# Pool-side preparation of the first one-hot rows in the expert-coefficient table phase

A Trainium2 kernel in raw Bass, reviewed for correctness before it was run.

## The reference

~~~python
import math
import jax, jax.numpy as jnp
from jax import lax
import numpy as np
D_MODEL = 1024
BATCH = 1
SEQ = 256
DEPTH = 2
N_HEADS = 8
N_KV_HEADS = 2
HEAD_DIM = 64
GQA_GROUP = N_HEADS // N_KV_HEADS
WINDOW = 128
ATTN_BLOCK = WINDOW
Q_DIM = N_HEADS * HEAD_DIM
KV_DIM = N_KV_HEADS * HEAD_DIM
N_BUCKETS = 32
MAX_DISTANCE = 128
POOL_WINDOWS = (2, 4, 8, 16)
POOL_GROUPS = 4
POOL_GROUP_DIM = 128
POOL_DIM = POOL_GROUPS * POOL_GROUP_DIM
GMLP_CHUNK = 128
GMLP_GROUPS = 4
GMLP_DIM = 512
GMLP_GROUP_DIM = GMLP_DIM // GMLP_GROUPS
N_BRANCHES = 3
GATE_DIM = N_BRANCHES * D_MODEL
SPLIT_POINTS = (Q_DIM, Q_DIM + KV_DIM, Q_DIM + 2 * KV_DIM, Q_DIM + 2 * KV_DIM + POOL_DIM, Q_DIM + 2 * KV_DIM + POOL_DIM + GMLP_DIM, Q_DIM + 2 * KV_DIM + POOL_DIM + 2 * GMLP_DIM)
IN_DIM = Q_DIM + 2 * KV_DIM + POOL_DIM + 2 * GMLP_DIM + GATE_DIM
PEER_HEADS = 8
N_KEYS = 128
N_EXPERTS = N_KEYS * N_KEYS
PEER_TOPK = 16
PEER_QDIM = 256
PEER_HALF = PEER_QDIM // 2
PEER_BLOCK = 128
EPS = 1e-6
NEG_INF = -1e30
kernel_name = "hybrid_gated_swa_pool_gmlp_peer"
def rmsnorm(x, gain):
    xf = x.astype(jnp.float32)
    y = xf * lax.rsqrt(jnp.mean(xf * xf, axis=-1, keepdims=True) + EPS)
    return (y * gain.astype(jnp.float32)).astype(x.dtype)
def t5_causal_bucket(dist):
    n = jnp.maximum(dist, 0)
    max_exact = N_BUCKETS // 2
    nf = jnp.maximum(n, 1).astype(jnp.float32)
    large = max_exact + (jnp.log(nf / max_exact) / math.log(MAX_DISTANCE / max_exact) * (N_BUCKETS - max_exact)).astype(jnp.int32)
    large = jnp.minimum(large, N_BUCKETS - 1)
    return jnp.where(n < max_exact, n, large)
def sliding_window_attention(q, k, v, sinks, rel_bias):
    B, S, _ = q.shape
    nb = S // ATTN_BLOCK
    q = q.reshape(B, nb, ATTN_BLOCK, N_KV_HEADS, GQA_GROUP, HEAD_DIM)
    k = k.reshape(B, nb, ATTN_BLOCK, N_KV_HEADS, HEAD_DIM)
    v = v.reshape(B, nb, ATTN_BLOCK, N_KV_HEADS, HEAD_DIM)
    def with_prev(t):
        prev = jnp.pad(t, ((0, 0), (1, 0), (0, 0), (0, 0), (0, 0)))[:, :-1]
        return jnp.concatenate([prev, t], axis=2)
    kk, vv = with_prev(k), with_prev(v)
    logits = jnp.einsum('bnqhgd,bnshd->bnhgqs', q, kk).astype(jnp.float32) * (HEAD_DIM ** -0.5)
    qi = jnp.arange(ATTN_BLOCK)[:, None]
    kj = jnp.arange(2 * ATTN_BLOCK)[None, :]
    dist = qi + ATTN_BLOCK - kj
    band = (dist >= 0) & (dist < WINDOW)
    bias = rel_bias[t5_causal_bucket(dist)].astype(jnp.float32)
    bias = bias.transpose(2, 0, 1).reshape(N_KV_HEADS, GQA_GROUP, ATTN_BLOCK, 2 * ATTN_BLOCK)
    before_start = (jnp.arange(nb) == 0)[:, None, None] & (kj < ATTN_BLOCK)[None]
    mask = band[None] & ~before_start
    logits = jnp.where(mask[None, :, None, None], logits + bias, NEG_INF)
    sink = sinks.astype(jnp.float32).reshape(N_KV_HEADS, GQA_GROUP)[:, :, None, None]
    m = jnp.maximum(jnp.max(logits, axis=-1, keepdims=True), sink)
    p = jnp.exp(logits - m)
    p = p / (jnp.sum(p, axis=-1, keepdims=True) + jnp.exp(sink - m))
    out = jnp.einsum('bnhgqs,bnshd->bnqhgd', p.astype(v.dtype), vv)
    return out.reshape(B, S, Q_DIM)
def multiscale_pool(z, w_pool, pool_scale):
    B, S, _ = z.shape
    zg = z.astype(jnp.float32).reshape(B, S, POOL_GROUPS, POOL_GROUP_DIM)
    csum = jnp.cumsum(zg, axis=1)
    count = jnp.arange(1, S + 1, dtype=jnp.float32)
    outs = []
    for gi, w in enumerate(POOL_WINDOWS):
        c = csum[:, :, gi]
        lagged = jnp.pad(c, ((0, 0), (w, 0), (0, 0)))[:, :S]
        mean = (c - lagged) / jnp.minimum(count, float(w))[None, :, None]
        outs.append(mean - zg[:, :, gi])
    d = jnp.stack(outs, axis=2).astype(z.dtype)
    y = jnp.einsum('bsgc,gcd->bsgd', d, w_pool)
    return y.reshape(B, S, POOL_DIM) * pool_scale
def chunked_spatial_gating(u, v, v_gain, w_s, b_s):
    B, S, _ = u.shape
    u = jax.nn.gelu(u)
    v = rmsnorm(jax.nn.gelu(v), v_gain)
    nc = S // GMLP_CHUNK
    v = v.reshape(B, nc, GMLP_CHUNK, GMLP_GROUPS, GMLP_GROUP_DIM)
    causal = jnp.tril(jnp.ones((GMLP_CHUNK, GMLP_CHUNK), dtype=bool))
    w = jnp.where(causal[None], w_s, jnp.zeros_like(w_s))
    mixed = jnp.einsum('gts,bcsgd->bctgd', w, v) + b_s.T[:, :, None]
    return u * mixed.reshape(B, S, GMLP_DIM)
def peer_ffn(h, w_query, sub_keys1, sub_keys2, expert_u, expert_v):
    B, S, D = h.shape
    tokens = h.reshape(-1, PEER_BLOCK, D)
    def block(xb):
        q = (xb @ w_query).reshape(PEER_BLOCK, PEER_HEADS, 2, PEER_HALF)
        s1 = jnp.einsum('thd,kd->thk', q[:, :, 0], sub_keys1).astype(jnp.float32)
        s2 = jnp.einsum('thd,kd->thk', q[:, :, 1], sub_keys2).astype(jnp.float32)
        v1, i1 = lax.top_k(s1, PEER_TOPK)
        v2, i2 = lax.top_k(s2, PEER_TOPK)
        cand = (v1[..., :, None] + v2[..., None, :]).reshape(PEER_BLOCK, PEER_HEADS, PEER_TOPK * PEER_TOPK)
        top, ci = lax.top_k(cand, PEER_TOPK)
        idx = jnp.take_along_axis(i1, ci // PEER_TOPK, axis=-1) * N_KEYS + jnp.take_along_axis(i2, ci % PEER_TOPK, axis=-1)
        gate = jax.nn.softmax(top, axis=-1)
        idx = idx.reshape(PEER_BLOCK, PEER_HEADS * PEER_TOPK)
        gate = gate.reshape(PEER_BLOCK, PEER_HEADS * PEER_TOPK)
        u_sel = expert_u[idx]
        act = jax.nn.gelu(jnp.einsum('td,tkd->tk', xb, u_sel).astype(jnp.float32))
        coeff = (gate * act).astype(xb.dtype)
        return jnp.einsum('tk,tkd->td', coeff, expert_v[idx])
    return lax.map(block, tokens).reshape(B, S, D)
def setup_inputs(seed: int = 0) -> dict:
    key = jax.random.key(seed)
    ks = jax.random.split(key, 24)
    f32 = jnp.float32
    L, D = DEPTH, D_MODEL
    def nrm(k, shape, scale):
        return jax.random.normal(k, shape, f32) * scale
    return {
        "x": nrm(ks[0], (BATCH, SEQ, D), 1.0),
        "rel_bias": nrm(ks[1], (N_BUCKETS, N_HEADS), 0.5),
        "final_gain": 1.0 + nrm(ks[2], (D,), 0.02),
        "attn_norm_gain": 1.0 + nrm(ks[3], (L, D), 0.02),
        "w_in": nrm(ks[4], (L, D, IN_DIM), D ** -0.5),
        "b_gate": nrm(ks[5], (L, GATE_DIM), 0.02),
        "attn_sinks": nrm(ks[6], (L, N_HEADS), 0.5),
        "w_pool": nrm(ks[7], (L, POOL_GROUPS, POOL_GROUP_DIM, POOL_GROUP_DIM), POOL_GROUP_DIM ** -0.5),
        "pool_scale": 1.0 + nrm(ks[8], (L, POOL_DIM), 0.02),
        "gmlp_v_gain": 1.0 + nrm(ks[9], (L, GMLP_DIM), 0.02),
        "w_spatial": nrm(ks[10], (L, GMLP_GROUPS, GMLP_CHUNK, GMLP_CHUNK), GMLP_CHUNK ** -0.5),
        "b_spatial": 1.0 + nrm(ks[11], (L, GMLP_GROUPS, GMLP_CHUNK), 0.02),
        "w_branch_a": nrm(ks[12], (L, Q_DIM, D), Q_DIM ** -0.5),
        "w_branch_b": nrm(ks[13], (L, POOL_DIM, D), POOL_DIM ** -0.5),
        "w_branch_c": nrm(ks[14], (L, GMLP_DIM, D), GMLP_DIM ** -0.5),
        "w_out": nrm(ks[15], (L, D, D), D ** -0.5),
        "ffn_norm_gain": 1.0 + nrm(ks[16], (L, D), 0.02),
        "peer_w_query": nrm(ks[17], (L, D, PEER_HEADS * PEER_QDIM), D ** -0.5),
        "peer_sub_keys1": nrm(ks[18], (L, N_KEYS, PEER_HALF), PEER_HALF ** -0.5),
        "peer_sub_keys2": nrm(ks[19], (L, N_KEYS, PEER_HALF), PEER_HALF ** -0.5),
        "peer_expert_u": nrm(ks[20], (L, N_EXPERTS, D), D ** -0.5),
        "peer_expert_v": nrm(ks[21], (L, N_EXPERTS, D), PEER_HEADS ** -0.5),
    }
def reference(x, rel_bias, final_gain, attn_norm_gain, w_in, b_gate, attn_sinks, w_pool, pool_scale, gmlp_v_gain, w_spatial, b_spatial, w_branch_a, w_branch_b, w_branch_c, w_out, ffn_norm_gain, peer_w_query, peer_sub_keys1, peer_sub_keys2, peer_expert_u, peer_expert_v):
    B, S, D = x.shape
    for l in range(DEPTH):
        h = rmsnorm(x, attn_norm_gain[l])
        proj = h @ w_in[l]
        q, k, v, pz, gu, gv, g = jnp.split(proj, SPLIT_POINTS, axis=-1)
        gates = jax.nn.sigmoid((g + b_gate[l]).astype(jnp.float32)).astype(x.dtype).reshape(B, S, N_BRANCHES, D)
        ya = sliding_window_attention(q, k, v, attn_sinks[l], rel_bias) @ w_branch_a[l]
        yb = multiscale_pool(pz, w_pool[l], pool_scale[l]) @ w_branch_b[l]
        yc = chunked_spatial_gating(gu, gv, gmlp_v_gain[l], w_spatial[l], b_spatial[l]) @ w_branch_c[l]
        merged = gates[:, :, 0] * ya + gates[:, :, 1] * yb + gates[:, :, 2] * yc
        x = x + merged @ w_out[l]
        h2 = rmsnorm(x, ffn_norm_gain[l])
        x = x + peer_ffn(h2, peer_w_query[l], peer_sub_keys1[l], peer_sub_keys2[l], peer_expert_u[l], peer_expert_v[l])
    return rmsnorm(x, final_gain)
_drawn_inputs = setup_inputs
def setup_inputs(seed=0):
    import zlib
    import numpy as np
    out = dict(_drawn_inputs(seed))
    spreads = {}
    factors = {'final_gain': 2.777,
     'b_gate': 2.976,
     'attn_sinks': 4.851,
     'gmlp_v_gain': 3.179,
     'b_spatial': 2.674}
    for name, (base, spread) in spreads.items():
        noise = np.random.default_rng([zlib.crc32(name.encode()), seed]).standard_normal(out[name].shape)
        drawn = base * np.exp(spread * noise) if base else spread * noise
        out[name] = __import__('jax').numpy.asarray(drawn.astype(out[name].dtype))
    for name, factor in factors.items():
        out[name] = (out[name] * factor).astype(out[name].dtype)
    return out
~~~

## The kernel before

This version passed the check below.

Parts that the change does not touch are left out, as marked.

~~~python
from contextlib import ExitStack
import numpy as np
import concourse.bass as bass
from concourse import mybir
F32 = mybir.dt.float32
F32R = mybir.dt.float32r
U32 = mybir.dt.uint32
ALU = mybir.AluOpType
ACT = mybir.ActivationFunctionType
AX = mybir.AxisListType
P = 128
D = 1024
KD = D // P
S = 256
TT = S // P
DEPTH = 2
HEADS, HD = 8, 64
QC = HEADS * HD // P
WINDOW = 128
BUCKETS, MAX_DIST = 32, 128
GROUPS = 4
POOL_WINDOWS = (2, 4, 8, 16)
PAD = 16
BR = 3
PH, TOPK, NK = 8, 16, 128
HALF_N = 512
EPS = 1e-6
NEG = -1e30
LOW = -3e38
TILE = 1024
RING = 4
STEPS = 4
T_PARAM = 0
T_Q = T_PARAM + 2
T_K = T_Q + QC
T_V = T_K + 1
T_PZ = T_V + 1
T_GU = T_PZ + GROUPS
T_GV = T_GU + GROUPS
T_MIX = T_GV + 4
MIX_HALF = BR * 6
T_WO = T_MIX + 2 * MIX_HALF
T_WQ = T_WO + 8
T_PU = T_WQ + 2 * PH
PARKED = 40
T_PV = T_PU + PARKED
T_MU = T_PV + PARKED
NT = T_PU + 2 * NK
assert T_PU % RING == 0 and PARKED % RING == 0 and NK % RING == 0 and RING == 4
MAIN = NK - PARKED
LOP = T_PV + MAIN
TERMS = ((0, 0), (0, 1), (1, 0))
C_SK = 0
C_WPOOL = C_SK + 2 * NK
C_WSP = C_WPOOL + GROUPS * P
C_AGAIN = C_WSP + GROUPS * P
C_FGAIN = C_AGAIN + KD
C_BGATE = C_FGAIN + KD
C_PSCALE = C_BGATE + BR * KD
C_VGAIN = C_PSCALE + GROUPS
C_SINK = C_VGAIN + GROUPS
C_BSP = C_SINK + HEADS
C_END = C_BSP + GROUPS * P
assert C_END <= 2 * TILE
K_ID = 0
K_IOTA = K_ID + P
K_CINV = K_IOTA + P
K_TRIL = K_CINV + GROUPS * S
K_OH = K_TRIL + P
NDIST = 2 * P + P - 1
K_END = K_OH + NDIST
PLAN = (
    [("h1T", "V")] * 4 + [("q", "A")] * 2 + [("kv", "A")] + [("lg0", "V")] * 2 + [("lg1", "V")] * 4
    + [("pz", "V")] * 2 + [("gu", "A")] * 2 + [("gv", "A")] * 2 + [("pT0", "A")] * 2 + [("pT1", "A")] * 4
    + [("attn", "A")] * 4 + [("pool", "V")] * 2 + [("gmlp", "V")] * 2
    + ([("gate", "A")] * 2 + [("branch", "V")] * 2) * (2 * BR)
    + [("wo", "V")] * 4 + [("h2T", "V")] * 4 + [("qq", "A")] * 8 + [("score", "A")] * 8 + [("sel", "A")] * 2
)
NG = len(PLAN)
NBANK = 8
NGV = sum(who == "V" for _, who in PLAN)
NGA = NG - NGV
NCHAIN = 61
NSCAL = 8
# ... lines 85 to 95 left out
def program(nc, x_in, stream, consts_in, rel_in, fgain_in, out):
    ctx = ExitStack()
    with ctx:
        def sb(name, shape, dt=F32):
            return ctx.enter_context(nc.sbuf_tensor(name, shape, dt))
        def sem(name):
            return ctx.enter_context(nc.semaphore(name))
# ... lines 103 to 113 left out
        ids = sb("ids", [P, 2 * P])
        stat = sb("stat", [P, 16])
        used = [0]
        def part(*shape, dt=F32, at=None):
# ... lines 118 to 123 left out
                v = v.bitcast(dt)
            if len(shape) == 1:
                return v
            names = [f"a{i}" for i in range(len(shape))]
            return v.rearrange(f"p ({' '.join(names)}) -> p {' '.join(names)}", **dict(zip(names[1:], shape[1:])))
        def halves_part(name, *shape):
            a = used[0]
            used[0] = a + 2 * int(np.prod(shape))
            return nc.alloc_sbuf_tensor_at(name, [P, 2, *shape], F32R, offset=area_base + 4 * a)
        gates_t = area[:, :].rearrange("p (e t) -> p e t", t=S)
        par = part(2 * TILE)
        bias_at = used[0]
        bias = part(HEADS, 2 * P)
        maps = part(GROUPS * S + P)
        mixed_h = [halves_part(f"{n}_halves", 4, S) for n in ("attn", "pool", "gmlp")]
        turned = part(4, 4, P, at=used[0])
        merged_h = halves_part("merged_halves", KD, S)
        hn_at = used[0]
        hn = part(TT, D)
        lg1 = part(HEADS, 2 * P, at=hn_at)
        qT_at = used[0]
        qT = part(QC, S)
        kT = part(S)
        v_tok = part(TT, P)
        lg0 = part(HEADS, P)
        pT0 = part(HEADS, P)
        pT1 = part(HEADS * 2, P, at=bias_at)
        attnT = part(QC, S, at=qT_at)
        zp = part(GROUPS, PAD + S)
        pooled_at = used[0]
        win = [part(GROUPS, PAD + S) for _ in POOL_WINDOWS]
        dT = part(GROUPS, S)
        poolT = part(GROUPS, S)
        uT = part(GROUPS, S)
        gv = part(TT, GROUPS * P)
        gmT = part(GROUPS, S)
        wsp = part(GROUPS, P)
        sig = part(2, 4, S, at=pooled_at)
        mergedT = part(KD, S, at=pooled_at + 2 * 4 * S)
        small = part(64)
        used_mix = used[0]
        used[0] = 2 * TILE
        qqT = part(PH, 2, S)
        used[0] = max(used[0], PARKED * S)
        row = part(TT, PH, 2, NK)
        val = part(TT, PH, 2, TOPK)
        idx = part(TT, PH, 2, TOPK, dt=U32)
        idf = part(TT, PH, 2, TOPK)
        cand = part(TT, PH, TOPK, TOPK)
        top = part(TT, PH, TOPK)
        ci = part(TT, PH, TOPK, dt=U32)
        ca = part(TT, PH, TOPK, dt=U32)
        cb = part(TT, PH, TOPK, dt=U32)
        caf = part(TT, PH, TOPK)
        cbf = part(TT, PH, TOPK)
        eq = part(PH, TOPK, TOPK)
        sel = part(3, TT, P)
        used[0] = max(used[0], used_mix)
        assert used[0] <= S * NK, used[0]
        x_row = x[:, :, :].rearrange("p t d -> p (t d)")
        selT = x_row[:, 0:3 * S].rearrange("p (c t) -> p c t", c=3)
        onehot1 = x_row[:, 3 * S:7 * S].rearrange("p (s u k) -> p s u k", s=STEPS, u=2)
        onehot2 = nc.alloc_sbuf_tensor_at("onehot2", [P, STEPS, 2, NK], F32, offset=coef_base)
        bank = [ctx.enter_context(nc.psum_tensor(f"bank{i}", [P, HALF_N], F32)) for i in range(NBANK)]
        acc = bank[0:4]
        bank_g = bank[4:8]
        bank_u = bank[6:8]
        act_row = act[:, :, :].rearrange("p s t -> p (s t)")
        relx = act_row[0:BUCKETS + 1, 0:HEADS]
        relv = act_row[0:HEADS, HEADS:HEADS + NDIST]
        oh = area[0:BUCKETS + 1, S * NK - NDIST:S * NK]
        scratch = nc.dram_tensor("rel_scratch", (HEADS, P, NDIST), F32).ap()
        ident = ids[:, K_ID:K_ID + P]
        iota = ids[:, K_IOTA:K_IOTA + P]
        cinv = maps[:, 0:GROUPS * S].rearrange("p (g t) -> p g t", g=GROUPS)
        tril = maps[:, GROUPS * S:]
        loaded = [sem(f"loaded{i}") for i in range(RING)]
        tiles_used = sem("tiles_used")
        x_loaded = sem("x_loaded")
        consts_loaded = sem("consts_loaded")
        rel_loaded = sem("rel_loaded")
        rel_low = sem("rel_low")
        rel_product = sem("rel_product")
        rel_vector = sem("rel_vector")
        rel_written = sem("rel_written")
        bias_loaded = sem("bias_loaded")
        maps_loaded = sem("maps_loaded")
        params_ready = sem("params_ready")
        hi_done = sem("hi_done")
        lo_pool = sem("lo_pool")
        lo_vector = sem("lo_vector")
        mixed_ready = sem("mixed_ready")
        scaled = sem("scaled")
        wsp_ready = sem("wsp_ready")
        sumsq_ready = sem("sumsq_ready")
        root_ready = sem("root_ready")
        rstd_ready = sem("rstd_ready")
        hn_ready = sem("hn_ready")
        groups_done = sem("groups_done")
        taken_v = sem("taken_v")
        taken_a = sem("taken_a")
        chain = sem("chain")
        scal = sem("scal")
        max_ready = sem("max_ready")
        exp_ready = sem("exp_ready")
        probs_ready = sem("probs_ready")
        diff_ready = sem("diff_ready")
        vhat_ready = sem("vhat_ready")
        gm_ready = sem("gm_ready")
        merged_ready = sem("merged_ready")
        shifted_ready = sem("shifted_ready")
        gexp_ready = sem("gexp_ready")
        sel_ready = sem("sel_ready")
        squares_ready = sem("squares_ready")
        onehot1_ready = sem("onehot1_ready")
        onehot2_ready = sem("onehot2_ready")
        outer_done = sem("outer_done")
        table_ready = sem("table_ready")
        act_done = sem("act_done")
        parked_ready = sem("parked_ready")
        product_ready = sem("product_ready")
        coef_hi = sem("coef_hi")
        coef_ready = sem("coef_ready")
        x_updated = sem("x_updated")
        fgain_loaded = sem("fgain_loaded")
        out_ready = sem("out_ready")
        out_written = sem("out_written")
        NQ = S // 2
        block = ctx.enter_context(nc.Block())
        @block.sync
        def _(sp):
            sp.dma_start(x[:, :, :], x_in.rearrange("b (t p) d -> p (b t) d", p=P)).then_inc(x_loaded, 16)
            sp.dma_start(ids[:, :], consts_in[:, 0:2 * P]).then_inc(consts_loaded, 16)
            sp.dma_start(oh, consts_in[0:BUCKETS + 1, K_OH:K_END]).then_inc(rel_loaded, 16)
            sp.dma_start(relx[0:BUCKETS, :], rel_in).then_inc(rel_loaded, 16)
            def load(n, s, l):
                sp.dma_start(ring[:, s, :], stream[bass.ds(l * NT + n, 1)].rearrange("a p c -> (a p) c"))\
                    .then_inc(loaded[s], 16)
            with sp.Fori(0, DEPTH) as l:
                sp.wait_ge(lo_pool, l * LOP + 1)
                sp.wait_ge(lo_vector, l * NK + 1)
                for s in range(RING):
                    load(s, s, l)
                sp.wait_ge(params_ready, l + 1)
                sp.dma_start(maps, consts_in[:, K_CINV:K_OH]).then_inc(maps_loaded, 16)
                sp.wait_ge(rel_written, 16)
                sp.dma_start(bias, bass.AP(scratch.tensor, P - 1, [[NDIST - 1, P], [P * NDIST, HEADS], [1, 2 * P]]))\
                    .then_inc(bias_loaded, 16)
                with sp.Fori(1, T_PV // RING + 1) as r:
                    for s in range(RING):
                        sp.wait_ge(lo_pool, l * LOP + r * RING + (s - RING + 2))
                        load(r * RING + s, s, l)
                with sp.Fori(1, PARKED // RING + 1) as r:
                    for s in range(RING):
                        sp.wait_ge(lo_vector, l * NK + r * RING + (s - RING + 2))
                        load(r * RING + (T_PV + s), s, l)
                for s in range(RING):
                    if s in (0, 1, 3):
                        sp.wait_ge(lo_pool, l * LOP + (T_PV + 1 + (1, 2, 0, 3)[s]))
                    else:
                        sp.wait_ge(lo_vector, l * NK + (PARKED + 2))
                    load(T_MU + RING + s, s, l)
                with sp.Fori(2, 2 * MAIN // RING) as r:
                    for s in range(RING):
                        if s % 2:
                            sp.wait_ge(lo_pool, l * LOP + r * 2 + (T_PV + 1 + (s - 1) // 2))
                        else:
                            sp.wait_ge(lo_vector, l * NK + r * 2 + (PARKED - 1 + s // 2))
                        load(r * RING + (T_MU + s), s, l)
            sp.wait_ge(x_updated, 2 * DEPTH)
            sp.dma_start(ring[:, 0, :], fgain_in).then_inc(fgain_loaded, 16)
            sp.wait_ge(out_ready, TT)
            sp.dma_start(out.rearrange("b (t p) d -> p (b t) d", p=P), x[:, :, :]).then_inc(out_written, 16)
            sp.wait_ge(out_written, 16)
        @block.gpsimd
        def _(pool):
            pool.memset(relx[BUCKETS:BUCKETS + 1, :], NEG).then_inc(rel_low, 1)
            pool.wait_ge(rel_low, 1)
            pool.wait_ge(rel_vector, 1)
            pool.dma_start(scratch, relv.unsqueeze(1).to_broadcast([HEADS, P, NDIST])).then_inc(rel_written, 16)
            pool.wait_ge(consts_loaded, 16)
            pool.sem_inc(lo_pool, 1)
            def low(n, s, l):
                pool.wait_ge(hi_done, l * (NT - 2) + n - 1)
                pool.tensor_tensor(halves[:, s, 1, :], ring[:, s, :], halves[:, s, 0, :].bitcast(F32), ALU.subtract)\
                    .then_inc(lo_pool, 1)
            with pool.Fori(0, DEPTH) as l:
                pool.wait_ge(params_ready, l + 1)
                pool.sem_inc(lo_pool, 2)
                low(2, 2, l)
                low(3, 3, l)
                pool.wait_ge(maps_loaded, l * 16 + 16)
                for g in range(GROUPS):
                    i = pool.tensor_tensor(wsp[:, g, :], par[:, C_WSP + g * P:C_WSP + (g + 1) * P], tril, ALU.mult)
                i.then_inc(wsp_ready, 1)
                with pool.Fori(1, T_PV // RING) as r:
                    for s in range(RING):
                        low(r * RING + s, s, l)
                def onehots(q, s):
                    pool.wait_ge(squares_ready, l * NQ + q + 1)
                    rows = onehot1[:, s].rearrange("p u k -> p (u k)")
                    pool.tensor_scalar(rows, rows, 1.0, 1.0, ALU.min, ALU.subtract).then_inc(onehot1_ready, 1)
                with pool.Fori(0, NQ // STEPS) as j:
                    for s in range(STEPS):
                        onehots(j * STEPS + s, s)
                low(T_MU, 0, l)
                with pool.Fori(0, (MAIN - 1) // 2) as r:
                    low(r * 4 + (T_MU + 1), 1, l)
                    low(r * 4 + (T_MU + 3), 3, l)
                low(NT - 3, 1, l)
        @block.scalar
        def _(a):
            eps = stat[:, 15:16]
            def norm_sums(l, count, half):
                for t in range(TT):
                    i = a.activation(hn[:, t, :], x[:, t, :], ACT.Square, accum_out=stat[:, t:t + 1])
                    i.then_inc(scal, 1)
                a.wait_ge(scal, l * NSCAL + count + TT)
                a.activation(stat[:, 2:4], stat[:, 0:2], ACT.Sqrt, bias=eps, scale=1.0 / D).then_inc(root_ready, 1)
                a.wait_ge(rstd_ready, l * 3 + (1 if half == 0 else 3))
                for t in range(TT):
                    a.activation(hn[:, t, :], x[:, t, :], ACT.Copy, scale=stat[:, 4 + t:5 + t]).then_inc(hn_ready, 1)
            a.wait_ge(x_loaded, 16)
            a.wait_ge(chain, 1)
            with a.Fori(0, DEPTH) as l:
                g = [0]
                next_tile = [2]
                def high(n, s):
                    a.wait_ge(loaded[s], l * (16 * NT // RING) + (n - s) * (16 // RING) + 16)
                    a.activation(halves[:, s, 0, :], ring[:, s, :], ACT.Copy).then_inc(hi_done, 1)
                def high_up_to(last):
                    while next_tile[0] <= last:
                        n = next_tile[0]
                        if n >= RING:
                            a.wait_ge(tiles_used, l * NT + (n - RING + 1))
                        high(n, n % RING)
                        next_tile[0] += 1
                def group(name):
                    while PLAN[g[0]][1] != "A":
                        g[0] += 1
                    assert PLAN[g[0]][0] == name, (PLAN[g[0]], name)
                    a.wait_ge(groups_done, l * NG + (g[0] + 1))
                    g[0] += 1
                    return bank[bank_of(g[0] - 1)]
                a.wait_ge(x_updated, l * 2)
                for n in range(2):
                    a.wait_ge(loaded[n], l * (16 * NT // RING) + 16)
                    a.activation(par[:, n * TILE:(n + 1) * TILE], ring[:, n, :], ACT.Copy).then_inc(scal, 1)
                a.wait_ge(scal, l * NSCAL + 2)
                a.sem_inc(params_ready, 1)
                norm_sums(l, 2, 0)
                high_up_to(RING - 1)
                for n in range(2):
                    high_up_to(T_Q + 2 * n + 1 + 3)
                    b = group("q")
                    a.activation(qT[:, 2 * n:2 * n + 2, :], b[:, :].rearrange("p (c t) -> p c t", c=2), ACT.Copy)\
                        .then_inc(taken_a, 1)
                high_up_to(T_V + 3)
                b = group("kv")
                a.activation(kT, b[:, 0:S], ACT.Copy)
                a.activation(v_tok, b[:, S:].rearrange("p (t c) -> p t c", t=TT), ACT.Copy).then_inc(taken_a, 1)
                high_up_to(T_PZ + 3)
                for n in range(2):
                    high_up_to(T_GU + 2 * n + 1 + 3)
                    b = group("gu")
                    a.activation(uT[:, 2 * n:2 * n + 2, :], b[:, :].rearrange("p (c t) -> p c t", c=2),
                                 ACT.Gelu_apprx_tanh).then_inc(taken_a, 1)
                for t in range(TT):
                    high_up_to(T_GV + 3 + 3)
                    b = group("gv")
                    a.activation(gv[:, t, :], b[:, :], ACT.Gelu_apprx_tanh).then_inc(taken_a, 1)
                a.wait_ge(taken_a, l * NGA + 7)
                for t in range(TT):
                    a.activation(attnT[:, 2 * t:2 * t + 2, :], gv[:, t, :].rearrange("p (c t) -> p c t", c=2), ACT.Square, accum_out=stat[:, 6 + t:7 + t])\
                        .then_inc(scal, 1)
                a.wait_ge(scal, l * NSCAL + 6)
                a.activation(stat[:, 8:10], stat[:, 6:8], ACT.Sqrt, bias=eps, scale=1.0 / (GROUPS * P))\
                    .then_inc(root_ready, 1)
                for blk, lg in ((0, lg0), (1, lg1)):
                    a.wait_ge(max_ready, l * 2 + (blk + 1))
                    for h in range(HEADS):
                        a.activation(lg[:, h, :], lg[:, h, :], ACT.Exp, bias=small[:, blk * 32 + h:blk * 32 + h + 1],
                                     accum_out=small[:, blk * 32 + 16 + h:blk * 32 + 17 + h])
                    a.activation(small[:, blk * 32 + 24:blk * 32 + 32], small[:, blk * 32 + 8:blk * 32 + 16], ACT.Exp)\
                        .then_inc(exp_ready, 1)
                for n in range(2):
                    b = group("pT0")
                    a.activation(pT0[:, 4 * n:4 * n + 4, :], b[:, :].rearrange("p (c t) -> p c t", c=4), ACT.Copy)\
                        .then_inc(taken_a, 1)
                for n in range(4):
                    b = group("pT1")
                    a.activation(pT1[:, 4 * n:4 * n + 4, :], b[:, :].rearrange("p (c t) -> p c t", c=4), ACT.Copy)\
                        .then_inc(taken_a, 1)
                for c in range(QC):
                    b = group("attn")
                    a.activation(attnT[0:HD, c, :], b[0:HD, 0:S], ACT.Copy)
                    a.activation(attnT[HD:P, c, :], b[HD:P, S:], ACT.Copy).then_inc(taken_a, 1)
                for hf in range(2):
                    for br in range(BR):
                        if 3 * hf + br >= 2:
                            a.wait_ge(taken_v, l * NGV + taken_before(first("gate") + 4 * (3 * hf + br - 1))[0])
                        for n in range(2):
                            high_up_to(T_MIX + 6 * (3 * hf + br) + 2 * n + 1 + 3)
                            b = group("gate")
                            for c in range(2):
                                col = C_BGATE + br * KD + hf * 4 + 2 * n + c
                                i = a.activation(sig[:, (3 * hf + br) % 2, 2 * n + c, :], b[:, c * S:(c + 1) * S],
                                                 ACT.Sigmoid, bias=par[:, col:col + 1])
                            i.then_inc(taken_a, 1)
                high_up_to(T_WO + 7 + 3)
                a.wait_ge(x_updated, l * 2 + 1)
                norm_sums(l, 6, 1)
                for h in range(PH):
                    high_up_to(T_WQ + 2 * h + 1 + 3)
                    b = group("qq")
                    a.activation(qqT[:, h], b[:, :].rearrange("p (c t) -> p c t", c=2), ACT.Copy).then_inc(taken_a, 1)
                for n in range(8):
                    b = group("score")
                    a.activation(row[:, n // 4, 2 * (n % 4):2 * (n % 4) + 2].rearrange("p h c k -> p (h c k)"),
                                 b[:, :], ACT.Copy).then_inc(taken_a, 1)
                def gelu(o, s):
                    a.activation(o, bank_u[s][:, 0:S], ACT.Gelu_apprx_tanh).then_inc(act_done, 1)
                high_up_to(T_PU + RING - 1)
                with a.Fori(0, PARKED // RING) as r:
                    for s in range(RING):
                        a.wait_ge(tiles_used, l * NT + r * RING + (T_PU + s + 1))
                        high(r * RING + (T_PU + RING + s), s)
                        gelu(gates_t[:, bass.ds(r * RING + s, 1), :].rearrange("p e t -> p (e t)"), s % 2)
                a.wait_ge(shifted_ready, l + 1)
                a.activation(sel[:, 2], sel[:, 2], ACT.Exp).then_inc(gexp_ready, 1)
                for t in range(TT):
                    b = group("sel")
                    for c, scale in ((0, -2.0), (1, 1.0), (2, -1.0)):
                        i = a.activation(selT[:, c, t * P:(t + 1) * P], b[:, c * P:(c + 1) * P], ACT.Copy, scale=scale)
                    i.then_inc(taken_a, 1)
                a.wait_ge(taken_a, l * NGA + NGA)
                def squares(q, s, reuse):
                    if reuse:
                        a.wait_ge(outer_done, l * NQ + q - (STEPS - 1))
                    for u in range(2):
                        i = a.activation(onehot1[:, s, u, :], iota, ACT.Square, bias=selT[:, 0, bass.ds(q * 2 + u, 1)],
                                         scale=2.0)
                    i.then_inc(squares_ready, 1)
                def table(q, s):
                    a.wait_ge(outer_done, l * NQ + q + 1)
                    a.activation(gates_t[:, PARKED:, bass.ds(q * 2, 2)],
                                 bank_g[s][:, 0:2 * NK].rearrange("p (t e) -> p e t", t=2)[:, PARKED:, :], ACT.Copy)\
                        .then_inc(table_ready, 1)
                for q in range(STEPS):
                    squares(q, q, False)
                    if q >= 2:
                        table(q - 2, q - 2)
                with a.Fori(1, NQ // STEPS) as j:
                    for s in range(STEPS):
                        squares(j * STEPS + s, s, True)
                        table(j * STEPS + (s - 2), (s - 2) % STEPS)
                for q in (NQ - 2, NQ - 1):
                    table(q, q % STEPS)
                with a.Fori(0, PARKED // RING) as r:
                    for s in range(RING):
                        a.wait_ge(tiles_used, l * NT + r * RING + (T_PV + s + 1))
                        high(r * RING + (T_PV + RING + s), s)
                def main(p, s, block=None, last=False):
                    a.wait_ge(tiles_used, l * NT + p + (T_MU + 1))
                    if not last:
                        high(p + (T_MU + RING), s)
                    if block is not None:
                        k = 1 if s == 1 else 0
                        a.wait_ge(coef_ready, l * NK + block - 1)
                        gelu(act[:, k, :], k)
                main(0, 0, PARKED)
                with a.Fori(0, MAIN // 2 - 2) as r:
                    main(r * 4 + 1, 1, r * 2 + (PARKED + 1))
                    main(r * 4 + 2, 2)
                    main(r * 4 + 3, 3, r * 2 + (PARKED + 2))
                    main(r * 4 + 4, 0)
                end = 2 * MAIN - 7
                main(end, 1, NK - 3)
                main(end + 1, 2)
                main(end + 2, 3, NK - 2)
                main(end + 4, 1, NK - 1, last=True)
            a.wait_ge(x_updated, 2 * DEPTH)
            for t in range(TT):
                a.activation(hn[:, t, :], x[:, t, :], ACT.Square, accum_out=stat[:, t:t + 1]).then_inc(scal, 1)
            a.wait_ge(scal, NSCAL * DEPTH + TT)
            a.activation(stat[:, 2:4], stat[:, 0:2], ACT.Sqrt, bias=eps, scale=1.0 / D).then_inc(root_ready, 1)
            a.wait_ge(rstd_ready, 3 * DEPTH + 1)
            for t in range(TT):
                a.activation(hn[:, t, :], x[:, t, :], ACT.Copy, scale=stat[:, 4 + t:5 + t]).then_inc(hn_ready, 1)
        @block.vector
        def _(v):
            v.memset(stat[:, 15:16], EPS).then_inc(chain, 1)
            v.sem_inc(lo_vector, 1)
            v.wait_ge(rel_product, 1)
            v.tensor_copy(relv, bank[0][0:HEADS, 0:NDIST]).then_inc(rel_vector, 1)
            with v.Fori(0, DEPTH) as l:
                links = [1]
                def link(ins):
                    links[0] += 1
                    ins.then_inc(chain, 1)
                    v.wait_ge(chain, l * NCHAIN + links[0])
# ... lines 525 to 553 left out
                def rstd(n, at, to):
                    v.wait_ge(root_ready, l * 3 + n)
                    v.reciprocal(stat[:, to:to + 2], stat[:, at:at + 2]).then_inc(rstd_ready, 1)
                rstd(1, 2, 4)
                v.wait_ge(params_ready, l + 1)
# ... lines 559 to 592 left out
                for t in range(TT):
                    i = v.tensor_scalar(gv[:, t, :], gv[:, t, :], stat[:, 10 + t:11 + t], None, ALU.mult)
                i.then_inc(vhat_ready, 1)
                for blk, lg in ((0, lg0), (1, lg1)):
# ... lines 597 to 602 left out
                for n in range(2):
                    b = group("pool")
                    v.tensor_tensor(
                        poolT[:, 2 * n:2 * n + 2, :], b[:, :].rearrange("p (c t) -> p c t", c=2),
# ... lines 607 to 652 left out
                def then_search(ins):
                    links[0] += 1
                    ins.then_inc(chain, 1)
                    v.wait_ge(chain, l * NCHAIN + links[0])
                    v.memset(stat[:, 14:15], 0.0)
                v.wait_ge(taken_a, l * NGA + NGA - 2)
                v.memset(stat[:, 14:15], 0.0)
                rows = [(t, h, c) for t in range(TT) for h in range(PH) for c in range(2)]
                for k in range(2):
# ... lines 662 to 785 left out
            v.wait_ge(root_ready, 3 * DEPTH + 1)
            v.reciprocal(stat[:, 4:6], stat[:, 2:4]).then_inc(rstd_ready, 1)
            v.wait_ge(fgain_loaded, 16)
            for t in range(TT):
# ... lines 790 to 793 left out
        def _(pe):
# ... lines 795 to 799 left out
            with pe.Fori(0, DEPTH) as l:
# ... lines 801 to 907 left out
                for n in range(2):
                    b = group("pool")
                    for c in range(2):
                        gg = 2 * n + c
# ... lines 912 to 1117 left out
def kernel(**inputs):
# ... lines 1119 to 1129 left out
    args = [nc.dram_tensor(f"in_{n}", a.shape, mybir.dt.from_np(a.dtype), kind="ExternalInput").ap()
            for n, a in arrays.items()]
    out = nc.dram_tensor("out_y", (1, S, D), F32, kind="ExternalOutput").ap()
# ... lines 1133 to 1136 left out
~~~

## The change

In each of the 128 steps per layer, Pool turns the squared key distances that ScalarE left in `onehot1` into the one-hot factor for the outer product. The change puts a one-column write to a spare statistics column between the wait on `squares_ready` and that arithmetic. A small instruction then comes directly after the semaphore wait, as the Vector search helper `then_search` already does with column 14. Results and semaphore totals are meant to stay the same.

~~~diff
--- before.py
+++ after.py
@@ -320,8 +320,9 @@
                     for s in range(RING):
                         low(r * RING + s, s, l)
                 def onehots(q, s):
                     pool.wait_ge(squares_ready, l * NQ + q + 1)
+                    pool.memset(stat[:, 13:14], 0)
                     rows = onehot1[:, s].rearrange("p u k -> p (u k)")
                     pool.tensor_scalar(rows, rows, 1.0, 1.0, ALU.min, ALU.subtract).then_inc(onehot1_ready, 1)
                 with pool.Fori(0, NQ // STEPS) as j:
                     for s in range(STEPS):
~~~

## The check

The check is the build for the chip, then a run in the instruction-level simulator with its race detector on. The run must end, and the outputs must be finite and agree with the reference within bounds. The ways it can end:

A. it passes
B. a data race: two accesses to the same memory (SBUF, PSUM or DRAM) that nothing orders, a PSUM bank conflict among them
C. a semaphore race: a wait that different increments can meet, or an increment or clear that is not ordered with a wait and can change what the wait sees
D. deadlock or hang: instructions wait on each other for ever, whether the build finds the cycle, the simulator stops, or the run times out
E. NaN or inf turns up in an output or on the way
F. wrong values: finite, but they differ from the reference by more than the check allows
G. a read of memory that was never written or still holds another tile's data, or an access out of bounds
H. the build refuses the kernel: no space, an operand or instruction that the hardware rules do not allow, or a check of the builder such as low-precision accumulation
I. the chip stops the program with an error

## The review, before the run

The change adds one instruction, `pool.memset(stat[:, 13:14], 0)`, to `onehots`. It runs `NQ` = 128 times per layer, from 32 trips of `Fori(0, NQ // STEPS)` with four steps each, so 256 times in all.

**Column 13 against other engines.** `stat` is its own allocation of 16 fp32 columns, so the write touches neither `area` nor the ring.
- The visible ScalarE uses are 0:2 and 6:8 (sums), 2:4 and 8:10 (roots), 4:6 (scale) and 15 (`eps`).
- The visible Vector uses are 2:4 into 4:6 through `rstd(1, 2, 4)`, 10:12 for the `gv` scaling, 14 as its own filler, and 15.
- No visible line reads or writes 12 or 13. The only `stat` constant set before the layer loop is column 15, so no constant is lost.
- The omitted Vector lines could still use column 13. A use before the selection would be ordered ahead of Pool: `squares_ready` follows ScalarE's `a.wait_ge(taken_a, l * NGA + NGA)`, which follows the `sel` groups. A use beside the one-hot loop would be a race, but nothing shown suggests one.

**Column 13 against Pool itself.** This place deserves the least trust.
- Memset q and memset q+1 write the same 512 bytes. Memset q+1 waits for `squares_ready` ≥ l·128+q+2.
- ScalarE's `squares(q+1)` waits only for `outer_done` ≥ l·128+q−2. That does not imply that Pool's step q has finished, so no semaphore orders neighbouring memsets.
- Their order is Pool's queue order. The Trainium skill (GPSIMD Engine Reference) gives each core 16 fixed partitions and warns about reads of partitions that a different core wrote. Here each core rewrites its own partitions with the same zero, and nothing reads the result.
- The accepted code already relies on ordered completion on Pool: four `wsp` products are written and only the last carries `i.then_inc(wsp_ready, 1)`.
- The explicit same-engine wait `a.wait_ge(taken_a, l * NGA + 7)` before `gv` is read guards read-after-write. A detector that demanded a semaphore for same-engine write-after-write would reject this version.

**Does the wait still cover `rows`?** `pool.wait_ge(squares_ready, l * NQ + q + 1)` precedes the memset, and `tensor_scalar` follows in the same stream. Even if the wait is carried by the memset, the in-place read of `onehot1[:, s]` comes later in that queue. ScalarE increments once per step, after `u` = 1. Safe.

**Counts.** The memset has no increment. `onehot1_ready` still rises by one per step from `tensor_scalar`, 128 per layer. `squares_ready`, `outer_done`, `lo_pool` and `hi_done` are unchanged.

**Reuse of `onehot1`.** From q = 4, `squares` waits for `outer_done` ≥ l·128+q−3, so the outer product of q−4 has finished. A slower Pool step only delays this chain.

**Deadlock.** The memset waits on nothing beyond the existing wait. Pool reaches `low(T_MU, 0, l)` later, but no step of the one-hot loop depends on that. No cycle is added.

**Build rules.** The operand is an fp32 `[128, 1]` SBUF slice at byte 52 of each row, which is 4-byte aligned. Pool already issues a memset on `relx`. Integer 0 and 0.0 have the same fp32 bits. There is no PSUM operand.

**Numerics and initialisation.** `min(·,1) − 1` on the squares is unchanged. The memset reads nothing, and column 13 feeds no computation in view.

**Port sharing.** A Pool instruction may make Vector wait for the shared SBUF port pair, per the Trainium skill (SBUF — State Buffer). That costs time and does not change results.

Chances: A 0.60, B 0.31, C 0.01, D 0.02, E 0.01, F 0.02, G 0.01, H 0.02, I 0.00.

Forecast: A

## The result

The version failed with a data race.

~~~text
RaceCondition: Single-core race (core 0)
WRITE(stat) without proper synchronization with prior op WRITE(stat) which is Pool instruction #130, but this WRITE is only synchronized with Pool instructions through #129.
Prior Instruction I-421 :  PL Memset wait:S[squares_ready]>=R[Pool_tmp_418] out=[dt.float32@stat_set+13:[[16, 128], [1, 1]]] mode=Const constant=0 
Current Instruction I-430 :  PL Memset wait:S[squares_ready]>=R[Pool_tmp_427] out=[dt.float32@stat_set+13:[[16, 128], [1, 1]]] mode=Const constant=0 
~~~

## The repair

A later version passed the same check. Against the failing version:

~~~diff
--- before.py
+++ after.py
@@ -315,19 +315,19 @@
                 pool.wait_ge(maps_loaded, l * 16 + 16)
                 for g in range(GROUPS):
                     i = pool.tensor_tensor(wsp[:, g, :], par[:, C_WSP + g * P:C_WSP + (g + 1) * P], tril, ALU.mult)
                 i.then_inc(wsp_ready, 1)
                 with pool.Fori(1, T_PV // RING) as r:
                     for s in range(RING):
                         low(r * RING + s, s, l)
                 def onehots(q, s):
                     pool.wait_ge(squares_ready, l * NQ + q + 1)
-                    pool.memset(stat[:, 13:14], 0)
+                    pool.tensor_tensor(stat[:, 10 + s:11 + s], iota[:, 0:1], iota[:, 0:1], ALU.mult)
                     rows = onehot1[:, s].rearrange("p u k -> p (u k)")
                     pool.tensor_scalar(rows, rows, 1.0, 1.0, ALU.min, ALU.subtract).then_inc(onehot1_ready, 1)
                 with pool.Fori(0, NQ // STEPS) as j:
                     for s in range(STEPS):
                         onehots(j * STEPS + s, s)
                 low(T_MU, 0, l)
                 with pool.Fori(0, (MAIN - 1) // 2) as r:
                     low(r * 4 + (T_MU + 1), 1, l)
                     low(r * 4 + (T_MU + 3), 3, l)
~~~

## Why

**The fault.** The added line is `pool.memset(stat[:, 13:14], 0)` in `onehots`. It writes the same column in all 128 steps of a layer, and the loop body holds four copies of it. The message names two of these copies, I-421 and I-430, both writing `stat_set+13` over 128 partitions. It reports one write after another with no proper synchronization between them.

**Why nothing orders them.** The only wait before the memset is `pool.wait_ge(squares_ready, l * NQ + q + 1)`, and both quoted instructions carry it. That wait proves that ScalarE finished `squares(q)`. It proves something about Pool only as far as ScalarE had itself waited on work that depends on Pool.

In steps 0 to 3, `squares(q, q, False)` waits for no `outer_done`. Memset 1 therefore learns nothing about Pool's step 0.

From step 4 on, ScalarE waits for `outer_done` ≥ `l * NQ + q - (STEPS - 1)`. For memset q+1 the threshold is l·128 + q − 2, so the outer products of steps 0 to q−3 are done. The `table` call for step q−2, which stands before `squares(q + 1)` in ScalarE's queue, waits for l·128 + q − 1 and adds step q−2. Steps q−1 and q are not covered, and memset q is the write being repeated. Within a layer, no semaphore in view ties neighbouring memsets.

Both instructions sit in Pool's queue in order, but the detector does not count queue order on Pool as ordering for two writes to the same bytes. That is the meaning of "only synchronized with Pool instructions through #129" when the earlier write is #130.

**The repair.** The part that matters is the destination `stat[:, 10 + s:11 + s]`. Neighbouring steps now write different columns, 10 to 13, and a column comes back after four steps.

Step q+4 waits for `squares(q + 4)`, which waits for `outer_done` ≥ l·128 + q + 1, the outer product of step q. That product consumes the one-hot row of step q. Its rows come from the `tensor_scalar` that carries `onehot1_ready` and follows the small write in Pool's queue. This is the same four-deep reuse that already protects `onehot1[:, s]`. The matching wait on the tensor engine is in lines left out.

At the layer boundary, ScalarE's last `table` call waits for `outer_done` ≥ l·128 + 128. That covers all of the previous layer's steps before `squares` starts again.

So the repair gives the repeated writes a real order and does not merely hide them from the check. Columns 10 and 11 were used earlier in the layer for the `gv` scaling. Reusing them is accepted by the passing run.

The change from `memset` to `tensor_tensor` on `iota[:, 0:1]` should have nothing to do with the cure, since the conflict is over the destination. `iota` is already covered by `pool.wait_ge(consts_loaded, 16)`. A memset into the rotating column was not run. Removing the memset gives back the earlier version, which passed.

**Not settled.** The trip in which the detector stopped is not pinned: #130 is not counted out here. No run separates the new column from the new opcode.

## On a chip

Probably only the checker objects: every memset writes the same zero, and no visible line reads column 13. The Trainium skill (GPSIMD Engine Reference) gives each Pool core its own 16 partitions, so each core would rewrite its own bytes with the same value in either order; this rests on that page and the visible code, and no chip run is shown.

## The review in hindsight

The review named the cause and chose another letter. It wrote that "no semaphore orders neighbouring memsets", worked out the `outer_done` threshold in `squares` rightly (it left out the later wait in `table`, which does not reach step q either), and added that a detector demanding a semaphore for same-engine write-after-write "would reject this version". It then forecast A with B at 0.31.

The step that went wrong is "The accepted code already relies on ordered completion on Pool: four `wsp` products are written". Those products go to `wsp[:, g, :]` for four different `g`. Within a layer the four do not overlap, so they show at most that a later increment covers earlier instructions. They say nothing of two writes to the same bytes.

Better precedents were in view. In `then_search` an instruction increments `chain`, Vector waits for it, and only then does the memset of column 14 run again. In `norm_sums`, `hn` is written by `Square`, and `a.wait_ge(scal, ...)` stands before the `Copy` that rewrites it. From step 4 on, ScalarE's `squares` rewrites `onehot1[:, s]` behind `outer_done`. Each of these rewrites has a semaphore path, and the new one has none between neighbouring steps. Reasoning that the zero is harmless answers a question about values, not about this detector.

## What to carry to other kernels

When a small filler instruction is added inside a loop, treat its destination as a buffer: find the semaphore path from one trip's write to the next write of the same bytes. Queue order on one engine did not satisfy the race detector here, even with the same constant written and no visible reader. A precedent for rewriting the same bytes must itself have overlapping writes; disjoint slices say nothing about that. If the loop already has a reuse depth guarded by a semaphore, rotating the scratch destination at that depth may put it under the same guard; check that the increment behind that guard follows the scratch write, and that no other engine uses the rotated columns unordered.
